# A change to a kernel

A Trainium2 kernel in raw Bass. Each change is traced through the code before it is run; then its result is given, and at the end why.

## The inputs

From the reference program:

~~~python
D_MODEL = 1024
BATCH = 1
SEQ = 512
DEPTH = 1
DA_HEADS = 4
DA_HEAD_DIM = 128
DA_V_DIM = 2 * DA_HEAD_DIM
DA_COLS = DA_HEADS * DA_V_DIM
MLA_HEADS = 8
MLA_NOPE_DIM = 128
MLA_ROPE_DIM = 64
MLA_QK_DIM = MLA_NOPE_DIM + MLA_ROPE_DIM
MLA_V_DIM = 128
MLA_Q_RANK = 384
MLA_KV_RANK = 256
MLA_COLS = MLA_HEADS * MLA_V_DIM
ROPE_THETA = 10000.0
REL_BUCKETS = 32
REL_MAX_DISTANCE = 128
PEER_HEADS = 8
PEER_N_KEYS = 128
PEER_N_EXPERTS = PEER_N_KEYS * PEER_N_KEYS
PEER_KEY_DIM = 256
PEER_HALF = PEER_KEY_DIM // 2
PEER_TOPK = 16
N_BRANCHES = 2
Q_BLOCK = 128
TOKEN_BLOCK = 128
EPS = 1e-6
DA_Q_COLS = DA_HEADS * 2 * DA_HEAD_DIM
DA_K_COLS = DA_HEADS * 2 * DA_HEAD_DIM
DA_V_COLS = DA_HEADS * DA_V_DIM
GATE_COLS = N_BRANCHES * D_MODEL
IN_SPLITS = (DA_Q_COLS, DA_K_COLS, DA_V_COLS, MLA_Q_RANK, MLA_KV_RANK, MLA_ROPE_DIM, GATE_COLS)
IN_COLS = DA_Q_COLS + DA_K_COLS + DA_V_COLS + MLA_Q_RANK + MLA_KV_RANK + MLA_ROPE_DIM + GATE_COLS
~~~

The reference program's inputs, by name, type and shape:

~~~text
x: float32 [1, 512, 1024]
w_in: float32 [1, 1024, 5824]
attn_norm: float32 [1, 1024]
da_q_norm: float32 [1, 128]
da_k_norm: float32 [1, 128]
da_lambda_q1: float32 [1, 128]
da_lambda_k1: float32 [1, 128]
da_lambda_q2: float32 [1, 128]
da_lambda_k2: float32 [1, 128]
da_out_norm: float32 [1, 256]
da_proj: float32 [1, 1024, 1024]
mla_q_latent_norm: float32 [1, 384]
mla_w_uq: float32 [1, 384, 1536]
mla_kv_latent_norm: float32 [1, 256]
mla_w_ukv: float32 [1, 256, 2048]
mla_q_norm: float32 [1, 192]
mla_k_norm: float32 [1, 192]
mla_proj: float32 [1, 1024, 1024]
w_out: float32 [1, 1024, 1024]
rel_bias: float32 [32, 4]
ffn_norm: float32 [1, 1024]
peer_w_query: float32 [1, 1024, 2048]
peer_sub_keys: float32 [1, 8, 2, 128, 128]
peer_u: float32 [1, 16384, 1024]
peer_v: float32 [1, 16384, 1024]
~~~

## The kernel

This version passes the check below. Parts that the changes do not touch are left out, as marked.

~~~python
from contextlib import ExitStack
import concourse.bass as bass
from concourse import mybir
F32 = mybir.dt.float32
F32R = mybir.dt.float32r
U32 = mybir.dt.uint32
ALU = mybir.AluOpType
ACT = mybir.ActivationFunctionType
AX_X = mybir.AxisListType.X
P = 128
D = 1024
DC = D // P
# ... lines 13 to 16 left out
DA_HEADS, DA_DIM, DA_V = 4, 128, 256
MLA_HEADS, NOPE, ROPE, MLA_V = 8, 128, 64, 128
Q_RANK, KV_RANK = 384, 256
LAM_INIT = 0.8 - 0.6
KEYS, TOPK, PEER_HEADS = 128, 16, 8
HK = PEER_HEADS * TOPK
QA, KA, VA, CQ, CKV, KR, GATES, IN_TILES = 0, 8, 16, 24, 27, 29, 30, 46
MEANS = {"d": (D, 0, P), "da": (DA_DIM, 0, P), "cq": (Q_RANK, 0, P), "ckv": (KV_RANK, 0, P), "ya": (DA_V, 0, P),
         "mla": (NOPE + ROPE, 0, P), "mla_even": (NOPE + ROPE, 0, ROPE), "mla_odd": (NOPE + ROPE, ROPE, P)}
G_ATTN, G_FFN, G_DAQ, G_DAK, G_DAOUT, G_QLAT, G_KVLAT, G_MQN, G_MQR, G_MKN, G_MKR, G_LAM, G_COLS = (
    0, 8, 16, 17, 18, 20, 23, 25, 26, 27, 28, 29, 33)
BIAS_LEN = 640
# ... lines 29 to 35 left out
class Scope:
    def __init__(self, nc, name):
        self.nc, self.name, self.stack, self.sems = nc, name, ExitStack(), []
# ... lines 39 to 47 left out
    def sem(self, name):
        self.sems.append(self.nc.alloc_semaphore(f"{self.name}_{name}"))
        return self.sems[-1]
class Chain:
    def __init__(self, eng, sem):
        self.eng, self.sem, self.n = eng, sem, 0
    def __call__(self, ins):
        self.n += 1
        ins.then_inc(self.sem, 1)
        self.eng.wait_ge(self.sem, self.n)
# ... lines 58 to 68 left out
def wait_all(eng, waits):
    for sem, value in waits:
        eng.wait_ge(sem, value)
# ... lines 72 to 74 left out
    def vector(self, dve, k):
        pass
    def scalar(self, act, k):
        pass
    def gpsimd(self, pool, k):
        pass
class Range:
    def __init__(self, slots, outs, chunks, c0, dest, d0, ready=None):
        self.slots, self.outs, self.chunks, self.c0, self.dest, self.d0, self.ready = (
            slots, outs, chunks, c0, dest, d0, ready)
class Stream:
    def __init__(self, s, nc, weights, base, act, ranges, slots):
        self.nc, self.weights, self.base, self.act, self.slots = nc, weights, base, act, slots
        self.raw = s.sb("raw", [P, slots, D])
        self.half = [[s.sb(f"half{b}{h}", [P, D], F32R) for h in range(2)] for b in range(2)]
        self.acc = [s.ps(f"acc{b}", [P, T]) for b in range(2)]
        self.raw_in = [s.sem(f"raw_in{b}") for b in range(slots)]
        self.hi_done, self.lo_done, self.mm_done, self.out_done, self.opened = (
            s.sem(x) for x in ("hi_done", "lo_done", "mm_done", "out_done", "opened"))
# ... lines 94 to 104 left out
    def width(self, n):
        r = self.range_of(n)
        return r.outs * r.chunks * P
    def sync(self, sp):
        def load(n, r, lap):
            width = self.width(n) if isinstance(n, int) else D
            sp.wait_ge(self.lo_done, n + 1)
            sp.wait_ge(self.opened, 1)
            sp.dma_start(self.raw[:, r, 0:width],
                         self.weights[bass.ds(n + self.base, 1)].rearrange("o p f -> p (o f)")[:, 0:width]
                         ).then_inc(self.raw_in[r], 16)
        for r in self.ranges:
            if r.outs * r.chunks == DC:
                each(sp, r.n0, r.n0 + r.slots, self.slots, load)
            else:
                for n in range(r.n0, r.n0 + r.slots):
                    load(n, n % self.slots, n // self.slots)
    def round_weights(self, a, n, r, lap, width):
# ... lines 123 to 132 stand in the diff
                i = (n - rng.n0) * rng.outs + j
                par = (rng.m0 + (r - rng.n0) * rng.outs + j) % 2
                a.wait_ge(self.mm_done, i + (rng.m0 + 1))
                self.nc.scalar.activation(rng.dest[:, bass.ds(i + rng.d0, 1), :].rearrange("p o t -> p (o t)"),
                                          self.acc[par][:], ACT.Copy).then_inc(self.out_done, 1)
            if not isinstance(n, int) or n + 2 < self.count:
# ... lines 139 to 159 stand in the diff
            for j in range(rng.outs):
                par = (rng.m0 + (r - rng.n0) * rng.outs + j) % 2
                pe.wait_ge(self.out_done, (n - rng.n0) * rng.outs + (rng.m0 + j + 1))
                for c in range(rng.chunks):
                    if first and j == 0 and rng.ready:
                        pe.wait_ge(*rng.ready(c))
                    at = (j * rng.chunks + c) * P
                    for k, (w, x) in enumerate(PASSES):
                        last = self.nc.tensor.matmul(
                            self.acc[par][:], self.half[r % 2][w][:, at:at + P], self.act[x][:, rng.c0 + c, :],
                            start=(c == 0 and k == 0), stop=(c == rng.chunks - 1 and k == 2))
                last.then_inc(self.mm_done, 1)
        if start == rng.n0:
            body(start, start % self.slots, start // self.slots, first=True)
            start += 1
        self.run(pe, start, end, body)
    def run(self, eng, start, end, body):
        whole = end - 2 if end - start > 2 * self.slots else end
        if end - start > 2 * self.slots:
            each(eng, start, whole, self.slots, body)
# ... lines 180 to 185 stand in the diff
    def at(self, k):
        start, end = k if isinstance(k, tuple) else (k, k + 1)
# ... lines 188 to 211 stand in the diff
                part.tensor(pe, k)
        @block.vector
        def _(dve):
            for part, k in order:
# ... lines 216 to 223 stand in the diff
    keyed = [((i + 0.5) / len(x), n, i, step) for n, x in enumerate(lists) for i, step in enumerate(x)]
    return [step for _, _, _, step in sorted(keyed, key=lambda t: t[:3])]
class Roots(Part):
    def __init__(self, s, nc, name, squares, runs, consts, bank, ring=2, common=None, sq=None):
        self.nc, self.squares, self.runs, self.consts, self.ring, self.common = (
            nc, squares, runs, consts, ring, common)
        self.columns = sum(len(x[2]) for x in squares)
        self.groups = sum(r[1] for r in runs)
        self.sums = bank[:, 0:self.columns * TB].rearrange("p (c b) -> p c b", b=TB)
        self.sq = sq if sq is not None else s.sb(f"{name}_sq", [P, ring, T])
        self.inv = s.sb(f"{name}_inv", [P, self.groups, TB])
        self.squared, self.summed, self.meaned, self.rooted, self.inverted, self.inner = (
            s.sem(f"{name}_{x}") for x in ("squared", "summed", "meaned", "rooted", "inverted", "inner"))
        self.col0, n = [], 0
        for x in squares:
# ... lines 239 to 245 stand in the diff
        return self.inverted, 1
    def scalar(self, act, k):
        nc = self.nc
        if k == "root":
            act.wait_ge(self.meaned, 1)
# ... lines 251 to 264 stand in the diff
            for b in range(TB):
                last = self.nc.tensor.matmul(self.sums[:, self.col0[k] + j, b:b + 1],
                                             self.sq[:, k % self.ring, b * P:(b + 1) * P],
                                             self.consts["over"][:, column:column + 1], start=True, stop=True)
        last.then_inc(self.summed, 1)
    def vector(self, dve, k):
        nc = self.nc
        if k != "root":
            return
        dve.wait_ge(self.summed, len(self.squares))
# ... lines 275 to 282 left out
        if self.common:
            start, end, col = self.common
# ... lines 285 to 289 left out
        dve.sem_inc(self.meaned, 1)
        dve.wait_ge(self.rooted, 1)
        nc.vector.reciprocal(self.inv[:], self.inv[:]).then_inc(self.inverted, 1)
class Apply(Part):
    def __init__(self, s, nc, name, groups, roots, consts, banks, split=None, free=(), tmp=None):
        self.nc, self.groups, self.roots, self.consts, self.banks, self.split, self.free = (
            nc, groups, roots, consts, banks, split, free)
        self.tmp = (tmp if tmp is not None else s.sb(f"{name}_tmp", [P, 2, T])) if split else None
        self.spread, self.scaled = s.sem(f"{name}_spread"), s.sem(f"{name}_scaled")
        if split:
            self.hi, self.lo = s.sem(f"{name}_hi"), s.sem(f"{name}_lo")
        self.first, n = [0], 0
        for _, outs in groups:
            n += len(outs)
            self.first.append(n)
    def steps(self, start=0, end=None):
        return [(self, k) for k in range(start, len(self.groups) if end is None else end)]
# ... lines 307 to 310 left out
    def tensor(self, pe, k):
        if k == 0:
            wait_all(pe, [self.roots.done()])
# ... lines 314 to 321 left out
    def vector(self, dve, k):
        nc = self.nc
        bank = self.banks[k % len(self.banks)]
        dve.wait_ge(self.spread, k + 1)
        for m, (tile, gain, dest) in enumerate(self.groups[k][1], start=self.first[k]):
            p0 = first_partition(tile)
            if self.split:
                if m >= 2:
                    dve.wait_ge(self.lo, m - 1)
                dest = self.tmp[:, m % 2, :]
            nc.vector.scalar_tensor_tensor(dest, tile, gain, bank[p0:p0 + tile.shape[0], :], ALU.mult, ALU.mult
                                           ).then_inc(self.scaled, 1)
    def scalar(self, act, k):
        if not self.split:
            return
        if k == 0:
            wait_all(act, self.free)
        for m, (_, _, chunk) in enumerate(self.groups[k][1], start=self.first[k]):
            act.wait_ge(self.scaled, m + 1)
            self.nc.scalar.activation(self.split[0][:, chunk, :], self.tmp[:, m % 2, :], ACT.Copy
                                      ).then_inc(self.hi, 1)
    def gpsimd(self, pool, k):
        if not self.split:
            return
        for m, (_, _, chunk) in enumerate(self.groups[k][1], start=self.first[k]):
            pool.wait_ge(self.hi, m + 1)
            self.nc.gpsimd.tensor_tensor(self.split[1][:, chunk, :], self.tmp[:, m % 2, :],
                                         self.split[0][:, chunk, :].bitcast(F32), ALU.subtract).then_inc(self.lo, 1)
class Attention(Part):
    def __init__(self, s, nc, blocks, consts, maps, vtiles, ps_s, ps_t, ps_o, neglam=None, factors_ready=(),
# ... lines 352 to 361 left out
        self.scored, self.maxed, self.exped, self.weighted, self.turned, self.turned_out, self.valued, self.stored, \
            self.inner = (s.sem(x) for x in ("scored", "maxed", "exped", "weighted", "turned", "turned_out",
                                             "valued", "stored", "inner"))
        self.chain = None
    def steps(self):
        return [(self, k) for k in range(len(self.blocks) + 3)]
    def tensor(self, pe, st):
        nc, N = self.nc, len(self.blocks)
        if st < N:
            n = st
            qb, pairs, _, _, _, _, ready = self.blocks[n]
# ... lines 373 to 461 left out
            nc.scalar.activation(self.blocks[n][5], self.ps_o[:, 0:self.vtiles * P].rearrange(
                "p (v q) -> p v q", v=self.vtiles), ACT.Copy).then_inc(self.stored, 1)
class Turn(Part):
# ... lines 465 to 472 stand in the diff
        tile, ready = self.tiles[n]
        wait_all(pe, ready)
        if n >= 2:
# ... lines 476 to 480 left out
    def scalar(self, act, n):
        act.wait_ge(self.turned, n + 1)
        self.nc.scalar.activation(self.tiles[n][0], self.banks[n % 2][:], ACT.Copy).then_inc(self.stored, 1)
class Rotate(Part):
    def __init__(self, s, nc, tiles, consts, bank):
        self.nc, self.tiles, self.consts, self.bank = nc, tiles, consts, bank
        self.turned = s.sb("rot_turned", [P, T])
        self.swapped, self.used, self.inner, self.rotated = (
            s.sem(f"rot_{x}") for x in ("swapped", "used", "inner", "rotated"))
        self.chain = None
    def steps(self):
        return [(self, k) for k in range(len(self.tiles))]
# ... lines 493 to 501 left out
    def vector(self, dve, n):
        nc, tile = self.nc, self.tiles[n][0]
        if self.chain is None:
            self.chain = Chain(dve, self.inner)
        dve.wait_ge(self.swapped, n + 1)
        if n >= 1:
            dve.wait_ge(self.rotated, n)
        nc.vector.tensor_tensor(self.turned[:], self.bank[:], self.consts["sin"][:], ALU.mult).then_inc(self.used, 1)
        self.chain(nc.vector.tensor_tensor(tile, tile, self.consts["cos"][:], ALU.mult))
        dve.wait_ge(self.used, n + 1)
        nc.vector.tensor_tensor(tile, tile, self.turned[:], ALU.add).then_inc(self.rotated, 1)
class Split(Part):
    def __init__(self, s, nc, name, tiles, act, free=()):
        self.nc, self.tiles, self.act, self.free = nc, tiles, act, free
        self.hi, self.lo = s.sem(f"{name}_hi"), s.sem(f"{name}_lo")
    def steps(self):
        return [(self, k) for k in range(len(self.tiles))]
    def chunk(self, c):
        return self.lo, c + 1
    def scalar(self, act, c):
        tile, ready = self.tiles[c]
        if c == 0:
            wait_all(act, self.free)
        wait_all(act, ready)
        self.nc.scalar.activation(self.act[0][:, c, :], tile, ACT.Copy).then_inc(self.hi, 1)
    def gpsimd(self, pool, c):
        pool.wait_ge(self.hi, c + 1)
        self.nc.gpsimd.tensor_tensor(self.act[1][:, c, :], self.tiles[c][0], self.act[0][:, c, :].bitcast(F32),
                                     ALU.subtract).then_inc(self.lo, 1)
class HandOver(Part):
    def __init__(self, *waits):
        self.waits = waits
    def tensor(self, pe, k):
        wait_all(pe, self.waits)
class Sigmoids(Part):
    def __init__(self, s, nc, gates):
        self.nc, self.gates = nc, gates.rearrange("p (g c) t -> p g c t", g=2)
        self.gated = s.sem("gated")
    def done(self, c):
        return self.gated, c + 1
    def scalar(self, act, c):
        g = self.gates[:, :, c, :]
        self.nc.scalar.activation(g, g, ACT.Sigmoid).then_inc(self.gated, 1)
class Merge(Part):
    def __init__(self, s, nc, ya, yb, gates, gated, yb_landed):
        self.nc, self.ya, self.yb, self.gates, self.gated, self.landed = nc, ya, yb, gates, gated, yb_landed
        self.inner, self.merged = s.sem("mg_inner"), s.sem("mg_merged")
    def done(self, c):
        return self.merged, c + 1
    def vector(self, dve, c):
        nc, ya, yb = self.nc, self.ya[:, c, :], self.yb[:, c, :]
        wait_all(dve, [self.gated(c)])
        nc.vector.tensor_tensor(ya, ya, self.gates[:, c, :], ALU.mult).then_inc(self.inner, 1)
        wait_all(dve, [self.landed(c)])
        nc.vector.tensor_tensor(yb, yb, self.gates[:, DC + c, :], ALU.mult).then_inc(self.inner, 1)
        dve.wait_ge(self.inner, 2 * c + 2)
        nc.vector.tensor_tensor(ya, ya, yb, ALU.add).then_inc(self.merged, 1)
class Residual(Part):
    def __init__(self, s, nc, x_dram, x2, projected, landed, x2_dram):
        self.nc, self.x_dram, self.x2, self.projected, self.landed, self.x2_dram = (
            nc, x_dram, x2, projected, landed, x2_dram)
        self.x_in, self.added, self.stored = s.sem("x_in"), s.sem("added"), s.sem("stored")
    def done(self, c):
        return self.added, c + 1
    def vector(self, dve, c):
        if c in ("load", "stored"):
            return
        dve.wait_ge(self.x_in, 16 * DC)
        wait_all(dve, [self.landed(c)])
        self.nc.vector.tensor_tensor(self.x2[:, c, :], self.x2[:, c, :], self.projected[:, c, :], ALU.add
                                     ).then_inc(self.added, 1)
    def scalar(self, act, c):
        if c == "load":
            for k in range(DC):
                act.dma_start(self.x2[:, k, :], self.x_dram[k]).then_inc(self.x_in, 16)
        elif c == "stored":
            act.wait_ge(self.stored, 16 * DC)
        else:
            act.wait_ge(self.added, c + 1)
            act.dma_start(self.x2_dram[c], self.x2[:, c, :]).then_inc(self.stored, 16)
class Tables(Part):
    def __init__(self, s, nc, dram, consts, bias, neglam, gains_in, row, banks):
        self.nc, self.dram, self.consts, self.bias, self.neglam, self.gains_in, self.row, self.banks = (
            nc, dram, consts, bias, neglam, gains_in, row, banks)
        self.relb = s.sb("relb", [33, DA_HEADS])
        self.relw = s.sb("relw", [33, DA_HEADS, P])
        self.onehot = s.sb("onehot", [33, BIAS_LEN])
        self.prod = s.sb("prod", [P, 2])
        self.lam = s.sb("lam", [P, 2])
        (self.filled, self.rel_in, self.wide, self.rowed, self.row_out, self.skewed, self.inner, self.lam_mm,
         self.lam_exp, self.prodd, self.bias_mm) = (
            s.sem(f"tb_{x}") for x in ("filled", "rel_in", "wide", "rowed", "row_out", "skewed", "inner", "lam_mm",
                                       "lam_exp", "prodd", "bias_mm"))
    def done(self):
        return self.skewed, 16 * DA_HEADS
    def gpsimd(self, pool, k):
        nc = self.nc
        if k == 0:
            nc.gpsimd.memset(self.relb[32:33, :], NEG).then_inc(self.filled, 1)
            pool.dma_start(self.relb[0:32, :], self.dram["rel_bias"][:, :]).then_inc(self.rel_in, 16)
            pool.dma_start(self.onehot[:], self.dram["onehot"][:, :]).then_inc(self.rel_in, 16)
        elif k == 1:
            pool.wait_ge(self.rowed, DA_HEADS + 1)
            pool.dma_start(self.dram["skew"].rearrange("h (q n) -> q h n", n=BIAS_LEN), self.row[:]
                           ).then_inc(self.row_out, 16)
        elif k == 2:
            pool.wait_ge(self.row_out, 16)
            for h in range(DA_HEADS):
                src = self.dram["skew"][h, P - 1:P - 1 + P * (BIAS_LEN - 1)]
                pool.dma_start(self.bias[:, h, :], src.rearrange("(q n) -> q n", n=BIAS_LEN - 1)[:, 0:T]
                               ).then_inc(self.skewed, 16)
    def vector(self, dve, k):
        if k > 0:
            return
        nc, g = self.nc, self.consts["gains"]
        chain = Chain(dve, self.inner)
        dve.wait_ge(self.filled, 1)
        dve.wait_ge(self.rel_in, 32)
        for h in range(DA_HEADS):
            nc.vector.tensor_copy(self.relw[:, h, :], self.relb[:, h:h + 1].to_broadcast([33, P])
                                  ).then_inc(self.wide, 1)
        wait_all(dve, [self.gains_in])
# ... lines 624 to 629 left out
                              (G_MKR, G_MQR, (NOPE + ROPE) ** -0.5)):
            chain(nc.vector.tensor_scalar(g[:, kg:kg + 1], g[:, kg:kg + 1], g[:, qg:qg + 1], scale, ALU.mult,
                                          ALU.mult))
        dve.wait_ge(self.lam_exp, 1)
        chain(nc.vector.tensor_tensor(self.neglam[:], self.lam[:, 1:2], self.lam[:, 0:1], ALU.subtract))
        chain(nc.vector.tensor_scalar(self.neglam[:], self.neglam[:], -LAM_INIT, None, ALU.add))
    def tensor(self, pe, k):
        if k > 0:
            return
        nc = self.nc
        pe.wait_ge(self.wide, DA_HEADS)
        for h in range(DA_HEADS):
            nc.tensor.matmul(self.banks[h][:], self.relw[:, h, :], self.onehot[:, 0:T], start=True, stop=True
                             ).then_inc(self.bias_mm, 1)
# ... lines 644 to 647 left out
        last.then_inc(self.bias_mm, 1)
        pe.wait_ge(self.prodd, 2)
        pe.wait_ge(self.rowed, 2)
        nc.tensor.matmul(self.banks[1][:, 0:2], self.consts["ones"][:], self.prod[:], start=True, stop=True
                         ).then_inc(self.lam_mm, 1)
    def scalar(self, act, k):
        if k > 0:
            return
        nc = self.nc
        for h in range(DA_HEADS):
            act.wait_ge(self.bias_mm, h + 1)
            nc.scalar.activation(self.row[:, h, 0:T], self.banks[h][:], ACT.Copy).then_inc(self.rowed, 1)
        act.wait_ge(self.bias_mm, DA_HEADS + 1)
# ... lines 661 to 666 left out
def first_layer(nc, query, dram, consts, act, spilled, gates):
    H, K = PEER_HEADS, TOPK
# ... lines 669 to 675 left out
    with Scope(nc, "fl") as s:
# ... lines 677 to 679 left out
        keys = s.sb("keys", [P, 2 * H, KEYS])
# ... lines 681 to 699 left out
        u_in = [s.sem(f"u_in{r}") for r in range(4)]
        spill_out = [s.sem(f"spill_out{b}") for b in range(2)]
        grid_out = [s.sem(f"grid_out{b}") for b in range(2)]
        u_hi, u_lo, a_done, gelued, opened = (s.sem(x) for x in ("u_hi", "u_lo", "a_done", "gelued", "opened"))
        keys_in, scored, score_out, inner, shifted, exped, picked, turned, pick_out = (
            s.sem(x) for x in ("keys_in", "scored", "score_out", "inner", "shifted", "exped", "picked", "turned",
                               "pick_out"))
        rows_i, rows_j, quad_done, quad_out = (s.sem(x) for x in ("rows_i", "rows_j", "quad_done", "quad_out"))
# ... lines 708 to 731 left out
        with nc.Block() as block:
            @block.sync
            def _(sp):
                sp.dma_start(keys[:], dram["keys"].rearrange("p (g n) -> p g n", n=KEYS)).then_inc(keys_in, 16)
                def load(n, r):
                    sp.wait_ge(u_lo, n + 1)
                    sp.wait_ge(opened, 1)
                    sp.dma_start(u_raw[:, r, :], dram["u"][bass.ds(n, 1)].rearrange("o p f -> p (o f)")
                                 ).then_inc(u_in[r], 16)
                def store(n, r):
                    sp.wait_ge(gelued, n + 3)
                    sp.wait_ge(opened, 1)
# ... lines 744 to 750 left out
                def store_chunk(tb, chunk, slot):
                    sp.wait_ge(quad_out, chunk * (CHUNK // QUAD) + (CHUNK // QUAD + 2))
                    sp.wait_ge(opened, 1)
# ... lines 754 to 769 left out
                for b in range(2):
                    sp.wait_ge(spill_out[b], 16 * KEYS // 2 + 16)
                    sp.wait_ge(grid_out[b], 16 * (T // CHUNK // 2) + 16)
            @block.gpsimd
            def _(pool):
                for count, free in ((u_lo, 4), (a_done, 2), (gelued, 2), (quad_done, 2), (quad_out, 2)):
                    pool.sem_inc(count, free)
                for b in range(2):
                    pool.sem_inc(spill_out[b], 16)
                    pool.sem_inc(grid_out[b], 16)
                pool.sem_inc(opened, 1)
                def rest(n, r, lap):
                    pool.wait_ge(u_hi, n + 1)
                    nc.gpsimd.tensor_tensor(u[r % 2][1][:], u_raw[:, r, :], u[r % 2][0][:].bitcast(F32), ALU.subtract
                                            ).then_inc(u_lo, 1)
                each(pool, 0, KEYS, 4, rest)
            @block.tensor
            def _(pe):
# ... lines 788 to 821 left out
            def _(a):
# ... lines 823 to 860 left out
            def _(dve):
# ... lines 862 to 865 left out
                def sync():
                    dve.wait_ge(inner, count[0])
# ... lines 868 to 935 left out
def second_layer(nc, dram, spilled, gates, x2_dram, out):
    U = 2 * JG
    with Scope(nc, "sl") as s:
# ... lines 939 to 946 left out
        v_in = [s.sem(f"v_in{r}") for r in range(4)]
        gel_in = [s.sem(f"gel_in{r}") for r in range(4)]
        gate_in = [s.sem(f"gate_in{b}") for b in range(2)]
        v_hi, v_lo, w_done, w_hi, w_lo, b_done, opened, added, stored, x2_in = (
            s.sem(x) for x in ("v_hi", "v_lo", "w_done", "w_hi", "w_lo", "b_done", "opened", "added", "stored",
                               "x2_in"))
        with nc.Block() as block:
            @block.sync
            def _(sp):
                def load(buffer, source, n, free, count, landed):
                    sp.wait_ge(free, count)
                    sp.wait_ge(opened, 1)
                    sp.dma_start(buffer, source[bass.ds(n, 1)].rearrange("o p f -> p (o f)")).then_inc(landed, 16)
# ... lines 960 to 968 left out
                for c in range(DC):
                    sp.dma_start(total[:, c, :], x2_dram[c]).then_inc(x2_in, 16)
                for c in range(DC):
                    sp.wait_ge(added, c + 1)
                    sp.dma_start(out[c], total[:, c, :]).then_inc(stored, 16)
                sp.wait_ge(stored, 16 * DC)
            @block.scalar
            def _(a):
                a.sem_inc(b_done, 2)
                def one_j(n, k, lap):
                    a.wait_ge(v_in[k % 4], lap * 32 + (16 * (k // 4) + 16))
                    a.wait_ge(b_done, n + 1)
                    nc.scalar.activation(v[k % 2][0][:], v_raw[:, k % 4, :], ACT.Copy).then_inc(v_hi, 1)
                    a.wait_ge(w_done, n + (U + 1))
                    nc.scalar.activation(w[k % 2][0][:], weighted[:, k % 2, :], ACT.Copy).then_inc(w_hi, 1)
                each(a, 0, KEYS, U, one_j)
            @block.vector
            def _(dve):
                dve.sem_inc(w_done, U)
                dve.sem_inc(v_lo, 4)
                dve.sem_inc(opened, 1)
                dve.sem_inc(w_lo, 2)
# ... lines 991 to 1005 left out
                def body(n, k, lap):
# ... lines 1007 to 1014 left out
                for c in range(DC):
                    dve.wait_ge(b_done, KEYS + 2)
                    nc.vector.tensor_tensor(total[:, c, :], total[:, c, :], ps[c][:], ALU.add).then_inc(added, 1)
            @block.tensor
            def _(pe):
# ... lines 1020 to 1033 left out
def program(nc, dram, out):
    USED_SEMAPHORES.clear()
    dram["skew"] = nc.dram_tensor("skew", [DA_HEADS, P * BIAS_LEN], F32).ap()
    gates = nc.dram_tensor("gates", [KEYS // JG, P, T // CHUNK, JG * CHUNK], F32).ap()
    spilled = nc.dram_tensor("spilled", [KEYS, P, T], F32).ap()
    x2_dram = nc.dram_tensor("x2", [DC, P, T], F32).ap()
    with Scope(nc, "all") as s:
# ... lines 1041 to 1047 left out
        with Scope(nc, "mix") as m:
# ... lines 1049 to 1053 left out
            with Scope(nc, "ltn") as a:
                extra = a.sb("extra", [P, 12, T])
                latent(nc, dram, consts, act, gain, wide, more, tile, extra)
                merge_and_query(nc, dram, consts, act, gain, wide, more, extra, x2_dram)
        recycle_semaphores(nc)
        first_layer(nc, wide, dram, consts, act, spilled, gates)
        second_layer(nc, dram, spilled, gates, x2_dram, out)
def differential(nc, dram, consts, bias, neglam, act, gain, wide, more, tile):
    with Scope(nc, "df") as s:
        lead = Range(16, 1, DC, 0, wide, 0)
        rest = Range(KR + 1 - 16, 1, DC, 0, more, 0)
        gate = Range(IN_TILES - GATES, 1, DC, 0, more, GATES - 16)
# ... lines 1066 to 1077 stand in the diff
        lead.ready = x_norm.chunk
        tables = Tables(s, nc, dram, consts, bias, neglam, (gains_in, 16), row, [ps_s[1][0], ps_s[1][1], ps_t, ps_o])
        roots = Roots(s, nc, "nqk", [(tile(n), [stream.landed(lead, n)], ["da"])
                                     for n in range(QA, VA)], [(0, 16, 1)], consts, ps_s[0][0], sq=sq)
        keys = Apply(s, nc, "ak", [(n, [(tile(n), gain(G_DAK), tile(n))]) for n in range(KA, VA)], roots, consts,
                     [ps_s[0][1], ps_s[1][0]])
        lat_roots = Roots(s, nc, "nl", [(tile(n), [stream.landed(rest, n - 16)], ["cq" if n < CKV else "ckv"]) for n in range(CQ, KR)],
                          [(0, 1, CKV - CQ), (CKV - CQ, 1, KR - CKV)], consts, ps_s[1][1], sq=sq)
        lat = Apply(s, nc, "al", [(0, [(tile(CQ + c), gain(G_QLAT + c), tile(CQ + c)) for c in range(CKV - CQ)]),
                                  (1, [(tile(CKV + c), gain(G_KVLAT + c), tile(CKV + c)) for c in range(KR - CKV)])],
                    lat_roots, consts, [ps_s[0][1], ps_s[1][0]])
        turn = Turn(s, nc, "tv", [(tile(VA + n), [stream.landed(rest, n)]) for n in range(CQ - VA)],
                    consts, [ps_t, ps_o])
        blocks = []
        for h in range(DA_HEADS):
            for qb in range(TB):
                blocks.append((qb, [[(tile(QA + 2 * h + k), tile(KA + 2 * h + k))] for k in range(2)],
                               [roots.inv[:, 2 * h + k, qb:qb + 1] for k in range(2)],
                               bias[:, h, :], [tile(VA + 2 * h + k) for k in range(2)],
                               wide[:, 2 * h:2 * h + 2, qb * P:(qb + 1) * P], [lat.done()]))
        attend = Attention(s, nc, blocks, consts, 2, 2, ps_s, ps_t, ps_o, neglam[:, 0:1],
                           factors_ready=[roots.done(), tables.done()], values_ready=[turn.done()])
# ... lines 1100 to 1106 stand in the diff
        class Fill(Part):
            def gpsimd(self, pool, k):
                if k == 0:
                    nc.gpsimd.memset(consts["ones"][:], 1.0).then_inc(filled, 1)
                    nc.gpsimd.memset(consts["eps"][:], EPS).then_inc(filled, 1)
                    nc.gpsimd.memset(consts["over"][:], 0.0).then_inc(filled, 1)
                    pool.wait_ge(filled, 3)
                    for n, (width, p0, p1) in enumerate(MEANS.values()):
                        nc.gpsimd.memset(consts["over"][p0:p1, n:n + 1], 1.0 / width).then_inc(filled, 1)
                        pool.wait_ge(filled, 4 + n)
            def tensor(self, pe, k):
                pe.wait_ge(filled, 3 + len(MEANS))
                if k == 1:
                    pe.wait_ge(consts_in, 32)
            def scalar(self, a, k):
                a.wait_ge(filled, 3 + len(MEANS))
            def vector(self, dve, k):
# ... lines 1124 to 1134 stand in the diff
                order.append((t_gate, k + 2))
        phase(nc, order, stream, sync)
def latent(nc, dram, consts, act, gain, wide, more, tile, extra):
    with Scope(nc, "la") as s:
        perm, cos, sin, mask = (s.sb(n, [P, w]) for n, w in (("perm", P), ("cos", T), ("sin", T), ("mask", T)))
        consts = dict(consts, perm=perm, cos=cos, sin=sin, mask=mask)
        consts_in = s.sem("consts_in")
# ... lines 1142 to 1144 left out
        r_qr = Range(2, 2, Q_RANK // P, 0, extra, 8)
# ... lines 1146 to 1149 left out
        stream = Stream(s, nc, dram["w"], IN_TILES, act, [r_qr, r_qn, r_v, r_kn, r_da], 2)
        lat = Split(s, nc, "sl", [(tile(CQ + c), []) for c in range(KR - CQ)], act)
        r_qr.ready = lat.chunk
# ... lines 1153 to 1155 left out
        half = lambda h: slice(ROPE * (h % 2), ROPE * (h % 2) + ROPE)
# ... lines 1157 to 1162 left out
        squares = [(tile(n), [], ["ya"]) for n in range(2 * DA_HEADS)]
# ... lines 1164 to 1171 left out
        roots = Roots(s, nc, "r", squares, [(0, DA_HEADS, 2), (c_q, MLA_HEADS, 2), (c_k, MLA_HEADS, 1)], consts,
                      ps_n, common=(K0, K0 + MLA_HEADS, c_k + MLA_HEADS))
        keys = Apply(s, nc, "ak", [(K0 + h, [(kn(h), gain(G_MKN), kn(h)), (kr(h), g_of(G_MKR, h), kr_out(h))])
                                   for h in range(MLA_HEADS)], roots, consts, [ps_b])
        turn = Turn(s, nc, "tw", [(more[:, h, :], [stream.landed(r_v, h)]) for h in range(MLA_HEADS)], consts,
# ... lines 1177 to 1186 left out
        attend = Attention(s, nc, blocks, consts, 1, 1, ps_s, ps_t, ps_o, factors_ready=[roots.done()],
                           values_ready=[turn.done()])
        def sync(sp):
            for name, t in (("perm", perm), ("cos", cos), ("sin", sin), ("mask", mask)):
                sp.dma_start(t[:], dram[name][:, :]).then_inc(consts_in, 16)
        class ConstsIn(Part):
            def tensor(self, pe, k):
                pe.wait_ge(consts_in, 64)
            def vector(self, dve, k):
# ... lines 1196 to 1202 stand in the diff
        order += weave(turn.steps(), roots.sum_steps(n_q)) + roots.root_step()
        da, steps = t(r_da), attend.steps()
        order += keys.steps(0, 2) + ya.steps(0, 1)
        for k, step in enumerate(steps):
            order.append(step)
            if k % 2 == 0:
                order += ya.steps(k // 2 + 1, k // 2 + 2) if k // 2 + 1 < DA_HEADS else []
            if k % TB == 1:
                order += keys.steps(k // TB + 2, k // TB + 3) if k // TB + 2 < MLA_HEADS else []
# ... lines 1212 to 1215 left out
def merge_and_query(nc, dram, consts, act, gain, wide, more, extra, x2_dram):
    with Scope(nc, "mq") as s:
        x2 = more[:, 0:DC, :]
        r_mla = Range(DC, 1, DC, 0, extra, 0)
        r_out = Range(DC, 1, DC, 0, extra, 0)
        r_q = Range(2 * PEER_HEADS, 1, DC, 0, wide, 0)
        stream = Stream(s, nc, dram["w"], IN_TILES + 18, act, [r_mla, r_out, r_q], 4)
        yb = Split(s, nc, "syb", [(extra[:, c, :], []) for c in range(DC)], act)
# ... lines 1224 to 1226 left out
        merge = Merge(s, nc, wide, extra, gates, sig.done, lambda c: stream.landed(r_mla, c))
        merged = Split(s, nc, "sm", [(wide[:, c, :], [merge.done(c)]) for c in range(DC)], act,
                       free=[stream.used(r_mla)])
        r_out.ready = merged.chunk
        add = Residual(s, nc, dram["xT"], x2, extra, lambda c: stream.landed(r_out, c), x2_dram)
        roots = Roots(s, nc, "nx2", [(x2[:, c, :], [add.done(c)], ["d"]) for c in range(DC)],
                      [(0, 1, DC)], consts, s.ps("n", [P, T]))
# ... lines 1234 to 1246 stand in the diff
    import numpy as np
    c = {"ident": np.eye(P, dtype=np.float32)}
    c["iota"] = np.tile(np.arange(KEYS, dtype=np.float32), (P, 1))
# ... lines 1250 to 1269 left out
def kernel(**inputs):
# ... lines 1271 to 1274 left out
    def tiles(w):
# ... lines 1276 to 1290 left out
    data = {
        "xT": np.ascontiguousarray(a["x"][0].T).reshape(DC, P, T),
        "w": np.concatenate([
            tiles(np.concatenate([w_in[:, :kr0 + ROPE], w_in[:, kr0:kr0 + ROPE], w_in[:, kr0 + ROPE:]], axis=1)),
            packed(uq[:, :, NOPE:].reshape(Q_RANK, -1), 2), packed(uq[:, :, :NOPE].reshape(Q_RANK, -1), 2),
            packed(ukv[:, :, NOPE:].reshape(KV_RANK, -1), 4), packed(ukv[:, :, :NOPE].reshape(KV_RANK, -1), 4),
# ... lines 1297 to 1312 left out
    arrays, dram = {}, {}
    for name, x in data.items():
        arrays[f"in_{name}"] = x
        dram[name] = nc.dram_tensor(f"in_{name}", x.shape, F32, kind="ExternalInput").ap()
# ... lines 1317 to 1320 left out
~~~

## The check

Each version is built for the chip and then run in the instruction-level simulator with its race detector on. The run must end, and the outputs must be finite and agree with the reference within bounds. A version can fail by a data race, a semaphore race, a deadlock, NaN or inf, wrong values, a read of memory that it has not written, or a refusal by the build. The simulator fills memory that was never written with NaN and refuses most reads of bytes that still belong to an earlier tile.

## Change 1, to the kernel above

~~~diff
--- before.py
+++ after.py
@@ -123,10 +123,6 @@
         a.wait_ge(self.raw_in[r], lap * 16 + 16)
         self.nc.scalar.activation(self.half[r % 2][0][:, 0:width], self.raw[:, r, 0:width], ACT.Copy
                                   ).then_inc(self.hi_done, 1)
-    def open_scalar(self, a):
-        a.sem_inc(self.out_done, 2)
-        for n in range(2):
-            self.round_weights(a, n, n % self.slots, n // self.slots, self.width(n))
     def scalar(self, a, rng, start, end):
         def body(n, r, lap):
             for j in range(rng.outs):
@@ -139,21 +135,16 @@
                 self.round_weights(a, n + 2, (r + 2) % self.slots, lap + (r + 2) // self.slots,
                                    self.width(n + 2) if isinstance(n, int) else D)
         self.run(a, start, end, body)
-    def rest(self, pool, n, r, width):
-        pool.wait_ge(self.hi_done, n + 1)
-        self.nc.gpsimd.tensor_tensor(self.half[r % 2][1][:, 0:width], self.raw[:, r, 0:width],
+    def rest(self, dve, n, r, width):
+        dve.wait_ge(self.hi_done, n + 1)
+        self.nc.vector.tensor_tensor(self.half[r % 2][1][:, 0:width], self.raw[:, r, 0:width],
                                      self.half[r % 2][0][:, 0:width].bitcast(F32), ALU.subtract
                                      ).then_inc(self.lo_done, 1)
-    def open_gpsimd(self, pool):
-        pool.sem_inc(self.lo_done, self.slots)
-        pool.sem_inc(self.opened, 1)
-        for n in range(2):
-            self.rest(pool, n, n % self.slots, self.width(n))
-    def gpsimd(self, pool, rng, start, end):
+    def vector(self, dve, rng, start, end):
         def body(n, r, lap):
             if not isinstance(n, int) or n + 2 < self.count:
-                self.rest(pool, n + 2, (r + 2) % self.slots, self.width(n + 2) if isinstance(n, int) else D)
-        self.run(pool, start, end, body)
+                self.rest(dve, n + 2, (r + 2) % self.slots, self.width(n + 2) if isinstance(n, int) else D)
+        self.run(dve, start, end, body)
     def tensor(self, pe, rng, start, end):
         def body(n, r, lap, first=False):
             pe.wait_ge(self.lo_done, n + (self.slots + 1))
@@ -180,6 +171,15 @@
             start = whole
         for n in range(start, end):
             body(n, n % self.slots, n // self.slots)
+class Opening(Part):
+    def __init__(self, stream):
+        self.stream = stream
+    def steps(self):
+        return [(self, n) for n in range(2)]
+    def scalar(self, act, n):
+        self.stream.round_weights(act, n, n, 0, self.stream.width(n))
+    def vector(self, dve, n):
+        self.stream.rest(dve, n, n, self.stream.width(n))
 class Tiles(Part):
     def __init__(self, stream, rng):
         self.stream, self.rng = stream, rng
@@ -188,24 +188,24 @@
         return self.rng, self.rng.n0 + start, self.rng.n0 + end
     def tensor(self, pe, k):
         self.stream.tensor(pe, *self.at(k))
-    def gpsimd(self, pool, k):
-        self.stream.gpsimd(pool, *self.at(k))
+    def vector(self, dve, k):
+        self.stream.vector(dve, *self.at(k))
     def scalar(self, act, k):
         self.stream.scalar(act, *self.at(k))
-def phase(nc, order, stream=None, sync=None):
+def phase(nc, order, stream, sync=None):
     with nc.Block() as block:
         @block.sync
         def _(sp):
             if sync:
                 sync(sp)
-            if stream:
-                stream.sync(sp)
+            stream.sync(sp)
         @block.gpsimd
-        def _(p):
-            if stream:
-                stream.open_gpsimd(p)
+        def _(pool):
+            pool.sem_inc(stream.lo_done, stream.slots)
+            pool.sem_inc(stream.out_done, 2)
+            pool.sem_inc(stream.opened, 1)
             for part, k in order:
-                part.gpsimd(p, k)
+                part.gpsimd(pool, k)
         @block.tensor
         def _(pe):
             for part, k in order:
@@ -216,8 +216,6 @@
                 part.vector(dve, k)
         @block.scalar
         def _(act):
-            if stream:
-                stream.open_scalar(act)
             for part, k in order:
                 part.scalar(act, k)
 def weave(*lists):
@@ -239,7 +237,7 @@
             self.col0.append(n)
             n += len(x[2])
     def sum_steps(self, start=0, end=None):
-        return [(self, k) for k in range(start, len(self.squares) if end is None else end)]
+        return [(self, k) for k in range(start, len(self.squares) + 1 if end is None else end)]
     def root_step(self):
         return [(self, "root")]
     def done(self):
@@ -251,14 +249,17 @@
             nc.scalar.activation(self.inv[:], self.inv[:], ACT.Sqrt, bias=self.consts["eps"][:, 0:1]
                                  ).then_inc(self.rooted, 1)
             return
+        if k == len(self.squares):
+            return
         tile, waits, _ = self.squares[k]
         wait_all(act, waits)
         if k >= self.ring:
             act.wait_ge(self.summed, k - self.ring + 1)
         nc.scalar.activation(self.sq[:, k % self.ring, :], tile, ACT.Square).then_inc(self.squared, 1)
     def tensor(self, pe, k):
-        if k == "root":
+        if k in ("root", 0):
             return
+        k -= 1
         pe.wait_ge(self.squared, k + 1)
         for j, name in enumerate(self.squares[k][2]):
             column = list(MEANS).index(name)
@@ -465,8 +466,8 @@
     def __init__(self, s, nc, name, tiles, consts, banks):
         self.nc, self.tiles, self.consts, self.banks = nc, tiles, consts, banks
         self.turned, self.stored = s.sem(f"{name}_turned"), s.sem(f"{name}_stored")
-    def steps(self):
-        return [(self, k) for k in range(len(self.tiles))]
+    def steps(self, start=0, end=None):
+        return [(self, k) for k in range(start, len(self.tiles) if end is None else end)]
     def done(self):
         return self.stored, len(self.tiles)
     def tensor(self, pe, n):
@@ -1066,12 +1067,13 @@
         stream = Stream(s, nc, dram["w"], 0, act, [lead, rest, gate], 4)
         ps_s = [[s.ps(f"s{b}{m}", [P, T]) for m in range(2)] for b in range(2)]
         ps_t, ps_o = s.ps("t", [P, T]), s.ps("o", [P, T])
-        gains_in, consts_in, filled, x_in = (s.sem(x) for x in ("gains_in", "consts_in", "filled", "x_in"))
+        gains_in, consts_in, filled = (s.sem(x) for x in ("gains_in", "consts_in", "filled"))
+        x_in = [s.sem(f"x_in{c}") for c in range(DC)]
         xT = more[:, CQ - 16:CQ - 16 + DC, :]
         row = more[:, GATES - 16 + 4:GATES - 16 + 9, :].rearrange("p a t -> p (a t)").rearrange(
             "p (h n) -> p h n", n=BIAS_LEN)
         sq, tmp = s.sb("sq", [P, 2, T]), s.sb("tmp", [P, 2, T])
-        x_roots = Roots(s, nc, "nx", [(xT[:, c, :], [(x_in, 16 * (c + 1))], ["d"])
+        x_roots = Roots(s, nc, "nx", [(xT[:, c, :], [(x_in[c], 16)], ["d"])
                                       for c in range(DC)], [(0, 1, DC)], consts, ps_s[0][0], sq=sq)
         x_norm = Apply(s, nc, "ax", [(0, [(xT[:, c, :], gain(G_ATTN + c), c) for c in range(DC)])], x_roots,
                        consts, [ps_s[0][1]], split=act, tmp=tmp)
@@ -1100,7 +1102,7 @@
         t_lead, t_rest, t_gate = Tiles(stream, lead), Tiles(stream, rest), Tiles(stream, gate)
         def sync(sp):
             for c in range(DC):
-                sp.dma_start(xT[:, c, :], dram["xT"][c]).then_inc(x_in, 16)
+                sp.dma_start(xT[:, c, :], dram["xT"][c]).then_inc(x_in[c], 16)
             sp.dma_start(consts["gains"][:], dram["gains"][:, :]).then_inc(gains_in, 16)
             for name in ("ident", "iota"):
                 sp.dma_start(consts[name][:], dram[name][:, :]).then_inc(consts_in, 16)
@@ -1124,11 +1126,13 @@
                 if k == 1:
                     dve.wait_ge(gains_in, 16)
         fill = Fill()
-        order = [(fill, 0), (tables, 0)] + x_roots.sum_steps() + x_roots.root_step() + [(fill, 1)] + x_norm.steps()
-        order += [(tables, 1), (tables, 2), (t_lead, (0, 16))]
-        order += weave(roots.sum_steps() + roots.root_step() + keys.steps(), [(t_rest, k) for k in range(rest.slots)])
-        order += weave(lat_roots.sum_steps() + lat_roots.root_step() + lat.steps(), turn.steps(),
-                       [(t_gate, k) for k in range(2)])
+        order = [(fill, 0)] + x_roots.sum_steps() + Opening(stream).steps() + x_roots.root_step()
+        order += [(fill, 1)] + x_norm.steps() + [(t_lead, (0, 2)), (tables, 0), (t_lead, (2, 4)), (tables, 1)]
+        order += [(tables, 2), (t_lead, (4, 16))]
+        order += weave(roots.sum_steps(), [(t_rest, k) for k in range(8)]) + roots.root_step()
+        order += [(t_rest, 8)] + weave(keys.steps(), turn.steps(0, 6), [(t_rest, k) for k in range(9, rest.slots)])
+        order += weave(lat_roots.sum_steps(), turn.steps(6), [(t_gate, 0)]) + lat_roots.root_step()
+        order += [(t_gate, 1)] + lat.steps()
         for k, step in enumerate(attend.steps()):
             order.append(step)
             if k + 2 < gate.slots:
@@ -1196,7 +1200,7 @@
                 dve.wait_ge(consts_in, 64)
         t = lambda r: [(Tiles(stream, r), k) for k in range(r.slots)]
         n_ya, n_q = 2 * DA_HEADS, 2 * DA_HEADS + 3 * MLA_HEADS // 2
-        order = lat.steps() + t(r_qr) + [(ConstsIn(), 0)]
+        order = weave(lat.steps(), Opening(stream).steps()) + t(r_qr) + [(ConstsIn(), 0)]
         order += weave(t(r_qn), rot.steps(), roots.sum_steps(0, n_ya))
         order += weave(t(r_v) + t(r_kn), roots.sum_steps(n_ya, n_q))
         order += [(HandOver(rot.done(4)), 0)]
@@ -1234,13 +1238,13 @@
         norm = Apply(s, nc, "ax2", [(0, [(x2[:, c, :], gain(G_FFN + c), c) for c in range(DC)])], roots, consts,
                      [s.ps("b", [P, T])], split=act, free=[stream.used(r_out)])
         r_q.ready = norm.chunk
-        order = [(add, "load")] + yb.steps()
+        order = [(add, "load")] + weave(yb.steps()[:2], Opening(stream).steps()) + yb.steps()[2:]
         for c in range(DC):
             order += [(Tiles(stream, r_mla), c), (sig, c), (merge, c)]
         order += merged.steps()
         for c in range(DC):
-            order += [(Tiles(stream, r_out), c), (add, c)] + (roots.sum_steps(c - 1, c) if c else [])
-        order += roots.sum_steps(DC - 1) + roots.root_step() + norm.steps()
+            order += [(Tiles(stream, r_out), c), (add, c)] + roots.sum_steps(c, c + 1)
+        order += roots.sum_steps(DC) + roots.root_step() + norm.steps()
         order += [(Tiles(stream, r_q), (0, r_q.slots)), (add, "stored")]
         phase(nc, order, stream)
 def shape_constants():
~~~

### Trace

1. The hunks, in order.
- `open_scalar` is removed: `sem_inc(out_done, 2)` and `round_weights` for n = 0, 1.
- `rest` moves from GpSimd to VectorE (`half[r%2][1]`, `raw`, `hi_done`, `lo_done`); `open_gpsimd` is removed.
- New `Opening`, steps 0 and 1: `round_weights` on ScalarE, `rest` on VectorE.
- `Tiles.gpsimd` becomes `Tiles.vector`; GpSimd gives the opening increments of `lo_done`, `out_done`, `opened`.
- The `open_scalar` call is dropped from `phase`.
- `sum_steps` gains one step; `Roots.scalar` skips k = len; `Roots.tensor` lags by one (`sq`, `squared`, `summed`).
- `Turn.steps` takes a range.
- `x_in` becomes eight semaphores, three hunks.
- New order in `differential`: `tables` after the first lead tiles, new weaves; banks `ps_s`, `ps_t`, `ps_o`, shared `sq`.
- `Opening` is woven into `latent` and `merge_and_query`; sum steps of `nx2` are re-indexed.

2. Opening increments. Can a `rest` increment of `lo_done` stand in for the opening 4? `rest(0)` waits `hi_done >= 1`, which needs `raw_in[0] >= 16`, whose load waits `opened >= 1`, raised after both `sem_inc` lines on GpSimd. So all VectorE increments follow the opening ones. For `out_done`: an evacuation waits `mm_done`, which needs `lo_done >= n + 5`, hence the same chain. Both counts keep one meaning.

3. `rest` on VectorE. Both inputs are SBUF from partition 0, same quadrant, fp32 read through `bitcast(F32)`, output in an `F32R` tile. The Trainium skill does not say whether VectorE may write float32r; no finding rests on it. Reuse of `half[r%2][1]`: `rest(n+2)` waits `hi_done >= n + 3`; `round_weights(n+2)` sits on ScalarE after `wait_ge(mm_done, i + m0 + 1)` of the last output of slot n. TensorE has finished reading that half. Reuse of `raw`: load n waits `lo_done >= n + 1`; n = 4 needs 5, that is `rest(0)` complete. In `Opening`, r = n matches n % slots for slots 4 and 2. Closed.

4. `x_in[c]`: one DMA and one wait of 16 each. Seven more semaphores against the 256 on the core, of which some are reserved; the scope's total cannot be formed from the printed lines.

5. Lagged sums, `x_roots`, steps 0 to 8. ScalarE step k squares into slot k % 2, and for k ≥ 2 waits `summed >= k - 1`. TensorE step k sums square k − 1 after `squared >= k`. Step 2 needs `summed >= 1`, from TensorE step 1; step 7 needs 6, from step 6; TensorE step 8 gives 8, the value VectorE waits for. In `latent`, ranges (0, n_ya), (n_ya, n_q), (n_q, len+1) are contiguous. In `merge_and_query`, steps 0 to 7 plus step 8 are all issued. No cycle: each producer stands earlier in `order` than its consumer.

6. Deadlock through VectorE's queue, `differential` start. VectorE: `rest(0)`, `rest(1)`, root, `x_norm`, `rest(2)`, `rest(3)`, `tables`. `rest(0)` needs ScalarE's `round_weights(0)`, behind the eight squares, which need only `x_in` and `summed`. `Tables.vector` waits `rel_in`, issued by GpSimd after the `x_norm` subtractions, which depend on earlier steps alone. It then waits `lam_exp`, from ScalarE after `lam_mm`, from TensorE's `tables` step, which precedes lead tile 2 and needs only `wide`, `prodd`, `rowed`. `rest(4)` comes afterwards and is needed by tile 4. No wait points backwards.

7. Gains. `Tables.vector` rescales key-gain columns. It now follows `x_norm`, which reads `G_ATTN` columns 0 to 7, not the printed `G_MKR`; lines 624 to 629 are left out. `keys` reads `G_DAK` later on the same engine, after the `chain` waits. `row` is `more[18:23]`, gate tiles 4 to 8; its store precedes `(tables, 2)`, and `xT` is `more[8:16]`, so no overlap. GpSimd's store reads `row` until `row_out`; gate tile 4 is step `k + 2` with k = 2 of attention, whose factors wait `tables.done()`; those waiting lines are left out and that order is unchanged.

8. Shared `sq` between `roots` and `lat_roots`, each with its own `squared` and `summed`. Reads: TensorE, `self.sq[:, k % self.ring, ...]`. `roots` has 16 squares; its last two sums read slot 0 (square 14, step 15) and slot 1 (square 15, step 16). The first two `lat_roots` squares have k < ring and wait only on `stream.landed`. Does something order them? Weave keys: step 16 has 16.5/17 = 0.97, rest tile 7 has 7.5/8 = 0.94, so the sum follows tile 7 but precedes `(t_rest, 8)` on TensorE. ScalarE's evacuation of tile 8 waits `mm_done`, and the Trainium skill (TensorE: Matmul & The Clock Gate) states that matmuls complete in program order. More directly, ScalarE's root step waits `meaned`, after `summed >= 16`. Closed. The same holds from `x_roots` to `roots`.

9. PSUM handover from `x_roots` and `x_norm`. `ps_s[0][0]` is rewritten by `roots` sums after lead tiles, which wait `x_norm.chunk`, downstream of the VectorE mean reads. `tables` uses `ps_s[1][0]`, `ps_s[1][1]`, `ps_t`, `ps_o`, unused before it; the later users run behind `mm_done`/`out_done` handshakes of lead tiles 4 to 15, whose evacuations follow the table copies on ScalarE. Lines 644 to 647, choosing the fifth bank, are left out.

10. Handover from `keys` to `lat`. Both write `[ps_s[0][1], ps_s[1][0]]`. `keys` has 8 groups; group 6 uses `ps_s[0][1]`, group 7 `ps_s[1][0]`, each read by VectorE after `wait_ge(self.spread, k + 1)`. `lat` step 0 on TensorE waits `lat_roots.done()`, the `inverted` increment on the reciprocal. That reciprocal stands on VectorE after every `keys` step, and the Trainium skill (PSUM — Partial Sum Buffer) gives VectorE's queue as strict FIFO, which is issue order. Is there a completion link? Rest has 14 slots; weave keys: `keys` 7 at 0.94, rest tile 13 at 4.5/5 = 0.9. Afterwards VectorE runs `rest` of gate 0, then the root step. No printed wait on `keys.scaled` lies between. The same layout held before the change (keys, then root, then `lat`). The change adds a `rest` between them and removes no wait here.

11. `turn` moved earlier. `turn` n waits `stream.landed(rest, n)` for tiles 0 to 5, all evacuated in the previous weave; tiles 6 and 7 likewise. It uses `ps_t`, `ps_o`, apart from the `keys` banks, and reads `ident`, covered by `(fill, 1)` waiting `consts_in >= 32`. `lat_roots` squares need rest tiles 8 to 12, landed earlier on ScalarE. Rest tiles 8 to 13 overwrite `xT`, read last by `x_norm`, upstream of lead tile 0.

12. `latent`. Weave: lat 0, Opening 0 (0.25), lat 1, lat 2, lat 3, Opening 1 (0.75), lat 4. VectorE now holds `rest` among `rot` steps; TensorE tile n needs `rest(n)`, issued at step n − 2, earlier in `order`. `rest` of the first `r_qr` steps waits only ScalarE. Lines 1212 to 1215, which place `r_da`, are left out.

13. `merge_and_query`. Per c, VectorE runs `rest(c+2)`, then `merge(c)`; ScalarE runs evacuation c, `round_weights(c+2)`, `sig(c)`. All forward. `roots` square c waits `add.done(c)`, and its sum now follows `r_out` tile c + 1, as before in effect. `add` waits `landed`, given before.

14. Weighing. No printed line yields a cycle, a miscount or an unwritten read. The riskiest new access is the first `lat_roots` squares into the shared `sq`, closed by ScalarE's `act.wait_ge(self.meaned, 1)`; next are the opening increments, closed by `sp.wait_ge(self.opened, 1)`. What remains is the bank handover of step 10 and the float32r output of step 3, the latter not decided by printed lines. The forecast is a pass, with a PSUM race as the likeliest alternative.

Verdict before the run: it passes the check (chance of passing: 66 in 100).

### Result

The version failed with a data race.

~~~text
RaceCondition: Serialization hazard (Pool instruction with Q7 core 2 writing SBUF partitions 32-47 then Pool instruction with Q7 core 0 writing SBUF partitions 32-47): the earlier instruction is Pool instruction #24 and engine Pool is only synchronized with Pool instructions through #22 when the current instruction issues; two Q7 cores both reading, or both writing, the same 16 SBUF partitions at the same time can corrupt data and hang the Pool engine (seen on trn2 hardware). Make the Pool engine wait for the earlier instruction's completion before it issues the current one.
Earlier instruction:
I-248 :  PL TensorTensor wait:S[df_ax_hi]>=8 out=[dt.float32r@all_act1_set+3584:[[4096, 128], [1, 512]]] in=[dt.float32@df_tmp_set+512:[[1024, 128], [1, 512]], dt.float32@all_act0_set+3584:[[4096, 128], [1, 512]]] op=AluOpType.subtract  update:S[df_ax_lo]++1
Current instruction:
I-249 :  PL Memset out=[dt.float32@df_relb_set+128:[[4, 1], [1, 4]]] mode=Const constant=4048155338  update:S[df_tb_filled]++1
~~~

## Trying a fix

The message names two Pool writes of partitions 32-47. I-248, Pool #24, is the subtraction of `x_norm`'s eighth chunk (`hi >= 8`); counted from partition 0, those partitions belong to core 2. I-249 is the memset of `self.relb[32:33, :]`; counted from partition 32, they belong to core 0. Pool is synchronized only through #22, and the memset has no wait. The new `order` set this off: `(tables, 0)` used to follow `Fill`, whose Pool waits cover every memset; now it follows `x_norm.steps()`. The repair must make Pool wait for all eight `x_norm.lo` increments before the memset, which keeps the new order. The other printed off-zero memset, `over[64:128]`, already has waits around it. After `relb`, Pool waits on `rowed`, downstream of `filled`.

~~~diff
--- before.py
+++ after.py
@@ -599,4 +599,5 @@
         nc = self.nc
         if k == 0:
+            wait_all(pool, self.free)
             nc.gpsimd.memset(self.relb[32:33, :], NEG).then_inc(self.filled, 1)
             pool.dma_start(self.relb[0:32, :], self.dram["rel_bias"][:, :]).then_inc(self.rel_in, 16)
@@ -1080,4 +1081,5 @@
         lead.ready = x_norm.chunk
         tables = Tables(s, nc, dram, consts, bias, neglam, (gains_in, 16), row, [ps_s[1][0], ps_s[1][1], ps_t, ps_o])
+        tables.free = [(x_norm.lo, DC)]
         roots = Roots(s, nc, "nqk", [(tile(n), [stream.landed(lead, n)], ["da"])
                                      for n in range(QA, VA)], [(0, 16, 1)], consts, ps_s[0][0], sq=sq)
~~~

`x_norm` has exactly eight chunks, so `lo` reaches `DC` only when every subtraction has completed, and all of them stand earlier on Pool: the wait closes the hazard and cannot deadlock. No semaphore or memory is added. The remaining risk is a later fault that this early stop hid, such as the bank handover from `keys` to `lat` or the new weaves around left-out lines. Their printed handshakes look complete, so a pass is more likely than not. Chance of passing: 76 in 100.

The patched version passed the check.

The pass confirms the cause and the edits together; the patched version was not run on a chip. Waiting for `lo` to reach `DC` cures the fault. The new wait also stands before the two `rel_in` DMAs. The wording "must make Pool wait for all eight" is too strong: the passing kernel's place for `(tables, 0)`, directly behind `(fill, 0)`, also supplied a wait.

## Why change 1 failed

The rule comes from the message: two Q7 cores may not both read, or both write, the same 16 partitions at once, even in different tensors. The Trainium skill (GPSIMD Engine Reference) agrees that consecutive Pool instructions are no barrier. On trn2 such an overlap has been seen to corrupt data and hang the engine; whether the two cores meet depends on timing. Before the change, VectorE's `dve.wait_ge(self.filled, 1)` preceded `x_norm` and protected the other side.

The trace in hindsight. Step 6 stood on the spot: "`Tables.vector` waits `rel_in`, issued by GpSimd after the `x_norm` subtractions, which depend on earlier steps alone." It tested that adjacency for deadlock only and did not ask whether the subtractions had completed. No step named the memset of `relb[32:33, :]` as the new Pool neighbour of those subtractions, although the `order` lines moved it away from `(fill, 0)`.

The printed code held the sign. `Fill.gpsimd` waits on `filled` around every `over[p0:p1]` column memset, while the memset of `relb[32:33, :]` had no wait of its own and had borrowed the last of those. Steps 7 and 9 followed `tables` on VectorE, in PSUM and through the `row` store, but not its memset on GpSimd. Step 14's list of what remains therefore lacks the overlap that failed.

The counts and weave keys of steps 5, 8, 10 and 12 recount correctly. Step 11 omits that gate tiles 0 and 1 overwrite the last two `xT` chunks. Two slips had no bearing on the failure: step 1 counts three hunks for `x_in` where the diff has two, and step 2's `n + 5` holds for streams of four slots, while the two slots in `latent` make it `n + 3`. The code behind the two doubts of step 14, the `keys` to `lat` bank handover and VectorE's float32r output, is unchanged in the patched version, which passed the simulator.

To carry over. When a step moves in the issue order, list its new GpSimd neighbours. Count the Q7 cores of each Pool compute instruction from the start partition of its operand. Where two such instructions put different cores on the same 16 partitions and both read or both write there, even in different tensors, Pool must know that the earlier one has completed before it issues the later one, by a direct wait, through a chain of waits or by an explicit drain. A write of `[32:33]` next to a full-width write is such a pair.
